# A change to a kernel

A Trainium2 kernel in raw Bass for eight cores. Each change is traced through the code before it is run; then its result is given, and at the end why.

## The inputs

From the reference program:

~~~python
D_MODEL = 1024
BATCH = 8
SEQ = 2048
DEPTH = 2
DEC_BATCH = 128
DEC_SEQ = 8
PAST_LEN = 16384
PAGE_SIZE = 128
N_MIXERS = 2
POOL_WINDOWS = (2, 4, 8, 16)
N_POOL_GROUPS = len(POOL_WINDOWS)
POOL_GROUP = D_MODEL // N_POOL_GROUPS
POOL_BUF = max(POOL_WINDOWS) - 1
CHUNK = 128
D_SGU = D_MODEL
N_SGU_GROUPS = 4
SGU_GROUP = D_SGU // N_SGU_GROUPS
D_FF = 4 * D_MODEL
EPS = 1e-6
N_POOL_LAYERS = (DEPTH + 1) // 2
N_SGU_LAYERS = DEPTH // 2
kernel_name = "pool_sgu_hybrid_decode_step"
def setup_inputs(seed: int = 0) -> dict:
    key = jax.random.key(seed)
    ks = jax.random.split(key, 24)
    f32 = jnp.float32
    nrm = lambda k, s, scale: jax.random.normal(k, s, f32) * scale
    return {
        "x_prompt": nrm(ks[0], (BATCH, SEQ, D_MODEL), 1.0),
        "x_sample": nrm(ks[1], (DEC_BATCH, DEC_SEQ, D_MODEL), 1.0),
        "c_prompt": nrm(ks[2], (BATCH, D_MODEL), 1.0),
        "c_sample": nrm(ks[3], (DEC_BATCH, D_MODEL), 1.0),
        "state_pool": nrm(ks[4], (N_POOL_LAYERS, DEC_BATCH, POOL_BUF, D_MODEL), 1.0),
        "norm_g": 1.0 + nrm(ks[5], (DEPTH, 2, D_MODEL), 0.05),
        "w_ada": nrm(ks[6], (DEPTH, D_MODEL, 6 * D_MODEL), 0.5 * D_MODEL ** -0.5),
        "b_ada": nrm(ks[7], (DEPTH, 6 * D_MODEL), 0.01),
        "w_pool": nrm(ks[8], (N_POOL_LAYERS, N_POOL_GROUPS, POOL_GROUP, POOL_GROUP), POOL_GROUP ** -0.5),
        "pool_scale": 1.0 + nrm(ks[9], (N_POOL_LAYERS, D_MODEL), 0.05),
        "sgu_w_in": nrm(ks[10], (N_SGU_LAYERS, D_MODEL, 2 * D_SGU), D_MODEL ** -0.5),
        "sgu_b_in": nrm(ks[11], (N_SGU_LAYERS, 2 * D_SGU), 0.01),
        "sgu_ln_g": 1.0 + nrm(ks[12], (N_SGU_LAYERS, D_SGU), 0.05),
        "sgu_ln_b": nrm(ks[13], (N_SGU_LAYERS, D_SGU), 0.01),
        "sgu_w_sp": nrm(ks[14], (N_SGU_LAYERS, N_SGU_GROUPS, CHUNK, CHUNK), CHUNK ** -0.5),
        "sgu_b_sp": 1.0 + nrm(ks[15], (N_SGU_LAYERS, N_SGU_GROUPS, CHUNK), 0.05),
        "sgu_w_out": nrm(ks[16], (N_SGU_LAYERS, D_SGU, D_MODEL), D_SGU ** -0.5),
        "mlp_w1": nrm(ks[17], (DEPTH, D_MODEL, D_FF), D_MODEL ** -0.5),
        "mlp_w2": nrm(ks[18], (DEPTH, D_FF, D_MODEL), D_FF ** -0.5),
        "final_g": 1.0 + nrm(ks[19], (D_MODEL,), 0.05),
    }
~~~

## The kernel

This version passes the check below. Parts that the changes do not touch are left out, as marked.

~~~python
import numpy as np
import concourse.bass as bass
import concourse.mybir as mybir
from concourse.bass_utils import run_bass_kernel_spmd
F32 = mybir.dt.float32
BF16 = mybir.dt.bfloat16
ALU = mybir.AluOpType
AF = mybir.ActivationFunctionType
D = 1024
NDC = 8
TP = 2048
TS = 128
T = TP + TS
NSEQ = 17
DFF = 4096
EPS = 1e-6
GR = [(0, 384), (384, 512), (896, 512), (1408, 384), (1792, 384)]
HW = T + 16 * len(GR)
SC = 2128
NRING = 7
NSQ = 9
GS = 5
RING = [(("ada", 0, 2), 0), (("ada", 0, 3), 1), (("wpool", 0, 0), 2), (("ada", 0, 4), 3), (("ada", 0, 5), 4),
# ... lines 24 to 34 left out
PIECES = [k for (k, s) in RING]
SLOT = dict(RING)
def pack_pieces(w_ada, w_pool, w_in, w_out, w1, w2):
    out = np.zeros((len(PIECES), 128, 4096), np.float32)
    src = {"ada": lambda l, a: w_ada[l][:, a * 512:(a + 1) * 512], "w1": lambda l, a: w1[l][:, a * 512:(a + 1) * 512],
           "w2": lambda l, a: w2[l][a * 512:(a + 1) * 512, :], "inu": lambda l, a: w_in[:, a * 512:(a + 1) * 512],
           "inv": lambda l, a: w_in[:, D + a * 512:D + (a + 1) * 512], "out": lambda l, a: w_out[:, a * 512:(a + 1) * 512],
           "wpool": lambda l, a: w_pool.reshape(1024, 256)}
    for i, (w, l, a) in enumerate(PIECES):
        blk = src[w](l, a)
        k = blk.shape[0] // 128
        m = blk.reshape(k, 128, blk.shape[1]).transpose(1, 0, 2).reshape(128, -1)
        out[i, :, 0:m.shape[1]] = m
    return out
class Signal:
    def __init__(self, nc, name, book, step=1):
        self.h = nc.alloc_semaphore(name)
        self.name = name
        self.book = book
        self.step = step
        self.n = 0
    def up(self, *key):
        self.n += self.step
        self.book[(self.name,) + key] = self.n
        return self.h
    def at(self, *key):
        if self.book["counted"]:
            return self.book[(self.name,) + key]
        return self.book.get((self.name,) + key, 1)
# ... lines 64 to 77 left out
def weave(na, nb):
    j = 0
    for i in range(na):
        yield 0, i
        while j < nb and (j + 1) * na <= (i + 1) * nb:
            yield 1, j
            j += 1
def steps(l):
    return [(b, g) for b in range((8, 2)[l]) for g in range(5)]
PAIRS = [(B, g) for B in range(1, 4) for g in ((4, 1, 2, 0, 3) if B == 3 else (4, 0, 1, 2, 3))]
PRODUCTS = {"P1": (0, 0), "P2": (0, 0), "P6": (0, 1), "P5": (1, 1), "P7": (1, 1), "P3": (0, 1), "P4": (1, 0)}
OPENS = ("P1", "P2", "P5")
CLOSES = ("P2", "P3", "P4")
INA = ("P1", "P6", "P7", "P4")
ASLOT = {}
# ... lines 93 to 97 left out
def build(book):
    nc = bass.Bass("TRN2", target_bir_lowering=False)
    def din(name, shape):
        return nc.dram_tensor(name, list(shape), F32, kind="ExternalInput")
    def dout(name, shape):
        return nc.dram_tensor(name, list(shape), F32, kind="ExternalOutput")
# ... lines 104 to 121 left out
    def sb(name, shape, dt):
        return nc.alloc_sbuf_tensor(name, list(shape), dt)
# ... lines 124 to 143 left out
    ps = [nc.alloc_psum_tensor("ps%d" % i, [128, 512], F32).ap() for i in range(8)]
    arb = arf.bitcast(BF16)
    sqf = sqt.bitcast(F32)
    def arF(lo, n):
        return arf[:, lo // 4:lo // 4 + n]
    def arB(lo, n):
        return arb[:, lo // 2:lo // 2 + n]
    def bcast(ap, *dims):
        return bass.AP(ap.tensor, ap.offset, [list(ap.ap[0])] + [list(d) for d in dims])
# ... lines 153 to 156 left out
    PSZ = 528 * 4 * 2
    WW, HH, H3, DS = V0, V0 + 4096, V0 + 9984, V0 + 14080
    GX = 6144
    VN, VPS, VBU, VFG, VBA, VLG, VLB, VCT, VRV, VCW = 0, 32, 40, 48, 56, 152, 160, 168, 304, 368
    ring.append(arB(BIAS, 4096))
    TSUM = 16384
    def vcol(c, n=1):
        return vecs[:, c:c + n]
    def mod_bc(l, v, dc0, ndc):
        base = modT[:, l, v, dc0, 1:2]
        if ndc == 1:
            return bcast(base, [1, 16], [0, 8])
        return bcast(base, [NSEQ, ndc], [1, 16], [0, 8])
    def mcol(l, v, dc):
        return modT[:, l, v, dc, 0:1]
    def hb(g):
        return GR[g][0] + 16 * (g + 1)
    def pv(key, b):
        return ring[SLOT[key]].rearrange("p (a b) -> p a b", b=b)
    def pool_w(kind, k):
        return ring[3].rearrange("p (q a b) -> p q a b", q=2, b=256)[:, kind, k, :]
    def poolsum(g):
        o2 = V0 + (g % 2) * 2 * PSZ
        o4 = o2 + PSZ
        return arB(o2, 4 * 528).rearrange("p (c t) -> p c t", t=528), arB(o4, 4 * 528).rearrange("p (c t) -> p c t", t=528)
    def ubuf(g):
        n = GR[g][1]
        return arB(8192 * (g % 2), 8 * n).rearrange("p (f t) -> p f t", t=n)
    def hidden(l, b, g):
        n = GR[min(g, 4)][1]
        if l == 1 and b > 1:
            off = 8192 * (PAIRS.index((b // 2, g)) % 2) + 8 * n * (b % 2)
        else:
            off = 4096 * ASLOT[l, b, g]
        return arB(off, 4 * n).rearrange("p (f t) -> p f t", t=n)
    def half(g):
        return (256 if g == 4 else GR[g][1]) // 2
    def hq(B, g, k, t):
        return hidden(1, 2 * B + k, g)[:, :, t * half(g):(t + 1) * half(g)]
    def tsum(g, i):
        return arB(TSUM + 2048 * (i - 2), 4 * half(g)).rearrange("p (f t) -> p f t", t=half(g))
    def wq(B, m, k):
        return pv(("w2", 1, 2 * B + k), 1024)[:, :, m * 512:(m + 1) * 512]
    def wsum(B, i):
        if B == 3:
            return {1: wq(2, 0, 0), 2: wq(2, 0, 1), 3: wq(2, 1, 0), 4: wq(2, 1, 1)}[i]
        flat = {1: sqt[:, 0:2048], 2: sqt[:, 2048:4096], 4: rst2.bitcast(BF16)}
        return wq(B, 1, 0) if i == 3 else flat[i].rearrange("p (f c) -> p f c", c=512)
    def factors(B, g, p):
        if p == "P1":
            return wq(B, 0, 0), hq(B, g, 0, 0)
        if p == "P2":
            return wq(B, 0, 1), hq(B, g, 1, 0)
        if p == "P3":
            return wsum(B, 4), hq(B, g, 1, 1)
        if p == "P4":
            return wq(B, 1, 1), tsum(g, 4)
        if p == "P5":
            return wsum(B, 1), hq(B, g, 0, 1)
        if p == "P6":
            return wsum(B, 2), tsum(g, 2)
        return wsum(B, 3), tsum(g, 3)
    def prbank(p, r):
        return (0 if p in INA else 2) + r // 2, 256 * (r % 2)
    def up_cols(l, b, g):
        if (l, b) == (0, 0) and g >= 4:
            return (hb(4), 256, 0) if g == 4 else (SC, 128, 256)
        return hb(g), GR[g][1], 0
    def cols(tag):
        if tag == "ms":
            return TP, 128
        if tag == "f3":
            return GR[3][0], 256
        if tag == "fr":
            return GR[3][0] + 256, 128
        if tag == "m4":
            return GR[4][0], 256
        return GR[int(tag[1])]
    SUMMED = ("g0", "g1", "g2", "g3", "n0", "g4", "n1", "n2", "f4", "f1")
    INBANK = SUMMED + ("f2", "f0", "f3", "fr")
    SHARED = {"f2": (6, 7), "f0": (4, 5, 6, 7)}
    RBUF = {"p0": 0, "p1": 1, "m0": 0, "p2": 1, "m1": 0, "m2": 1, "p3": 0, "p4": 1, "m3": 0, "m4": 1, "ms": 0,
            "n3": 1, "n4": 0, "f2": 1, "f0": 0}
    ACCUM = {t: i % 4 for i, t in enumerate(SUMMED)}
    NORMBANK = 7
    def sig(name):
        return Signal(nc, name, book)
    def dma(name):
        return Signal(nc, name, book, 16)
# ... lines 246 to 251 left out
    tail_out, last_out, new_out, y_out = dma("tail_out"), dma("last_out"), dma("new_out"), dma("y_out")
    v_out = {"P": dma("vP_out"), "S": dma("vS_out")}
    acc = sig("acc")
    silu_d = sig("silu_done")
# ... lines 256 to 261 left out
    relu_d = sig("relu_done")
    hid_d = sig("hidden_done")
    u_d = sig("u_done")
    v_d = sig("v_done")
# ... lines 266 to 268 left out
    mod_d = sig("mod_done")
    z_d = sig("z_done")
    sum_d = sig("poolsum_done")
    corr_d = sig("corr_done")
    aw_d = sig("aw_done")
    affv_d = sig("affine_dve")
    x_d = sig("x_done")
    st_d = sig("sample_scaled")
    zl_d = sig("zl_done")
    hist_d = sig("hist_done")
    smod_d = sig("sample_mod")
    tab_d = sig("table_done")
    lnst_d = sig("lnst_done")
    vn_d = sig("v_normed")
    mixb_d = sig("mix_biased")
    uv_d = sig("uv_done")
    vo_d = sig("v_scaled")
    y_d = sig("y_done")
    t_d = sig("hidden_summed")
    ws_d = sig("weights_summed")
    add_d = sig("squares_added")
    lnr_d = sig("ln_root")
    yp_d = sig("y_pool")
    def tensor(pe):
        held = [None] * 8
        turn, rota = [0], [list(range(7))]
        read = {}
        def bank(b, freed, *key):
            if held[b] is not None:
                was, k = held[b]
                pe.wait_ge(was.h, was.at(*k))
            held[b] = (freed, key)
            return ps[b]
        def next_bank(name, freed, *key):
            b = rota[0][turn[0] % len(rota[0])]
            turn[0] += 1
            book[("bank",) + name] = b
            return bank(b, freed, *key)
        def need_piece(key):
            s = ring_in[SLOT[key]]
            pe.wait_ge(s.h, s.at(key))
        def stat(tag):
            t0, n = cols(tag)
# ... lines 312 to 334 left out
        def ada(l, a):
            key = ("ada", l, a)
            p = next_bank(key, mod_d, l, a, "sum")
            need_piece(key)
            if (l, a) == (0, 2):
                pe.wait_ge(silu_d.h, silu_d.at("c"))
            for jj in range(4):
                for dc in range(NDC):
                    ins = pe.matmul(p[:, jj * 32:jj * 32 + NSEQ], pv(key, 512)[:, dc, jj * 128:(jj + 1) * 128], siluT[:, dc, :],
                                    start=(dc == 0), stop=(dc == 7))
            ins.then_inc(acc.up(*key), 1)
        def busy(k):
            b = rota[0][turn[0] % len(rota[0])]
            turn[0] += 1
            if held[b] is not None:
                was, kk = held[b]
                pe.wait_ge(was.h, was.at(*kk))
            held[b] = None
            for _ in range(k):
                pe.matmul(ps[b], ones, bcast(ones, [0, 4], [1, 128]), start=True, stop=True)
        def pm(g, dco):
            t0, n = GR[g][0], (GR[g][1] if g < 4 else 256)
            c0 = hb(g)
            P2, P4 = poolsum(g)
            gi, oc = dco // 2, dco % 2
            p = next_bank(("pm", g, dco), x_d, "pm", g, dco)
            lst = []
            for cc in range(2):
# ... lines 363 to 367 left out
                elif gi == 2:
                    srcs = [(0, P4[:, cc, 16 - s:16 - s + n]) for s in (0, 4)]
                else:
                    srcs = [(0, P2[:, 2 + cc, 16 - s:16 - s + n]) for s in (0, 8)]
# ... lines 372 to 393 left out
        def up(l, b, g, fc):
            key = ("w1", l, b)
            c0, n, a0 = up_cols(l, b, g)
            p = next_bank(("up", l, b, g, fc), relu_d, l, b, g, fc)
            if fc == 0:
                need_piece(key)
                if b == 0 and g == GS:
                    pe.wait_ge(smod_d.h, smod_d.at(0, 1, 2))
                elif b == 0 and l == 1 and g == 4:
                    pe.wait_ge(smod_d.h, smod_d.at(1, 1, 2))
            for dc in range(NDC):
                if b == 0 and fc == 0 and g < GS:
                    if l == 0 and dc % 2:
                        pe.wait_ge(affv_d.h, affv_d.at("m%d" % g, dc))
                    else:
                        pe.wait_ge(affa_d.h, affa_d.at("mn"[l] + "%d" % g, dc))
                ins = pe.matmul(p[:, 0:n], pv(key, 512)[:, dc, fc * 128:(fc + 1) * 128], hT[:, dc, c0:c0 + n],
                                start=(dc == 0), stop=(dc == 7))
            ins.then_inc(acc.up("up", l, b, g, fc), 1)
        def dn(l, b, g, dco, part=None):
# ... lines 414 to 425 left out
            for fc in range(4):
                if dco == 0:
                    pe.wait_ge(hid_d.h, hid_d.at(l, b, g, fc))
                ins = pe.matmul(p[:, 0:w], pv(key, 1024)[:, fc, dco * 128:(dco + 1) * 128], av[:, fc, a0:a0 + w],
                                start=(fc == 0), stop=(fc == 3))
            ins.then_inc(acc.up(*name), 1)
        def dn2(name, freed, B, g, dco, a0, w):
            p = next_bank(name, freed, *name)
            for k in range(2):
                key = ("w2", 1, 2 * B + k)
                if dco == 0:
                    need_piece(key)
                    pe.wait_ge(hid_d.h, hid_d.at(1, 2 * B + k, g, 3))
                for fc in range(4):
                    ins = pe.matmul(p[:, 0:w], pv(key, 1024)[:, fc, dco * 128:(dco + 1) * 128], hidden(1, 2 * B + k, g)[:, fc, a0:a0 + w],
                                    start=(k == 0 and fc == 0), stop=(k == 1 and fc == 3))
            ins.then_inc(acc.up(*name), 1)
        def ds(B, dco):
            dn2(("ds", B, GS, dco), st_d, B, 4, dco, 256, 128)
        def pr(B, g, p):
            n = half(g)
            W, H = factors(B, g, p)
            need_piece(("w2", 1, 2 * B))
            need_piece(("w2", 1, 2 * B + 1))
            if p in ("P1", "P2", "P3"):
                pe.wait_ge(hid_d.h, hid_d.at(1, 2 * B + (p != "P1"), g, 3))
            if p in ("P3", "P5", "P6", "P7"):
                pe.wait_ge(ws_d.h, ws_d.at(B, {"P3": 4, "P5": 1, "P6": 2, "P7": 3}[p]))
            if p in ("P4", "P5", "P6", "P7"):
                pe.wait_ge(t_d.h, t_d.at(B, g, {"P4": 4, "P5": 1, "P6": 2, "P7": 3}[p]))
            for r in range(4):
                b, c = prbank(p, r)
                if held[b] is not None:
                    was, k = held[b]
                    pe.wait_ge(was.h, was.at(*k))
                    held[b] = None
                if r % 2 == 0 and b in read:
                    pe.wait_ge(x_d.h, x_d.at(*read[b]))
                read[b] = ("pr", B, g, p, r)
                for fc in range(4):
                    ins = pe.matmul(ps[b][:, c:c + n], W[:, fc, r * 128:(r + 1) * 128], H[:, fc, :],
                                    start=(p in OPENS and r % 2 == 0 and fc == 0),
                                    stop=(p in CLOSES and r % 2 == 1 and fc == 3), skip_group_check=True)
                ins.then_inc(acc.up("pr", B, g, p, r), 1)
        def close_pr():
            for b in range(4):
                held[b] = (x_d, read[b])
        def sp(hf):
            p = next_bank(("sp", hf), st_d, "sp", hf)
            Ww = arB(WW, 2048).rearrange("p (a b) -> p a b", b=256)
            dS = arB(DS, 1024).rearrange("p (c t) -> p c t", t=128)
# ... lines 477 to 486 left out
        def tab():
            p = next_bank(("tab",), tab_d, "bias", 7)
            for gi in range(4):
                pe.wait_ge(tab_d.h, tab_d.at("wsp", gi))
                ins = pe.matmul(p[:, gi * 128:(gi + 1) * 128], ones, wsp[:, gi, 0, :], start=True, stop=True)
            ins.then_inc(acc.up("tab"), 1)
# ... lines 493 to 506 left out
        def gv(g, tt, hf):
            key = ("inv", 1, hf)
            c0 = hb(g) + tt * 128
            p = next_bank(("gv", g, tt, hf), v_d, g, tt, hf)
            if g == 0 and tt == 0:
                need_piece(key)
                s = binv_in
                pe.wait_ge(s.h, s.at("b"))
                pe.wait_ge(const_d.h, const_d.at("first"))
            for dc in range(NDC):
                pe.matmul(p, hT[:, dc, c0:c0 + 128], pv(key, 512)[:, dc, :], start=(dc == 0), stop=False)
            pe.matmul(p, first, binv[:, hf * 512:(hf + 1) * 512], start=False, stop=True).then_inc(acc.up("gv", g, tt, hf), 1)
        def mx(g, cc):
            t0, n = GR[g]
            p = next_bank(("mx", g, cc), uv_d, g, cc)
            for tt in range(n // 128):
                if cc == 0:
                    pe.wait_ge(vn_d.h, vn_d.at(g, tt))
                kk = 1 if t0 + tt * 128 >= TP else 0
                c0 = hb(g) + tt * 128
                ins = pe.matmul(p[:, tt * 128:(tt + 1) * 128], hT[:, cc, c0:c0 + 128], wsp[:, cc // 2, kk, :], start=True, stop=True)
            ins.then_inc(acc.up("mx", g, cc), 1)
# ... lines 529 to 541 left out
        def two(f, a, g, *js):
            for j in js:
                f(0, a, g, j)
# ... lines 545 to 715 left out
        for B, g in PAIRS[:-1]:
# ... lines 717 to 760 left out
    TILES = [(g, tt) for g in range(5) for tt in range(GR[g][1] // 128)]
    VTURN = TILES[:14] + ["smod"] + TILES[14:]
    def vslot(who):
        return V0 + 4096 * (VTURN.index(who) % 2)
    def scalar(act):
        slots = [None] * NSQ
        turn = [0]
        def claim(lo, hi, freed, *key):
            done = []
            for i in range(lo, hi):
                if slots[i] is not None and slots[i] not in done:
                    was, k = slots[i]
                    act.wait_ge(was.h, was.at(*k))
                    done.append(slots[i])
                slots[i] = (freed, key)
        def sq(tag, *dcs):
            t0, n = cols(tag)
            kind, g = tag[0], tag[1]
            for dc in dcs:
                if kind == "p":
                    if dc == 0:
                        s = x_in[int(g)]
                        act.wait_ge(s.h, s.at("x"))
                elif tag == "ms":
                    act.wait_ge(x_d.h, x_d.at("sp", dc // 4))
                elif kind == "m":
                    act.wait_ge(x_d.h, x_d.at("pm", int(g), dc))
                elif kind == "n":
                    act.wait_ge(x_d.h, x_d.at("ots" if g == "4" else "ot", int(g), dc))
                elif tag in ("f3", "fr"):
                    act.wait_ge(x_d.h, x_d.at("dn", 1, 7, 3, dc, "3r".index(g)))
                elif kind == "f":
                    act.wait_ge(x_d.h, x_d.at("pr", 3, int(g), "P3" if dc < 4 else "P4", dc % 4))
                    if g == "4":
                        act.wait_ge(x_d.h, x_d.at("dss", 3, GS, dc))
                elif g == "4":
                    act.wait_ge(x_d.h, x_d.at("dns", 0, 7, 4, dc))
                else:
                    act.wait_ge(x_d.h, x_d.at("dn", 0, 7, int(g), dc))
                if tag in SUMMED:
                    a = ACCUM[tag]
                    si = a if dc == 0 else (a + 1 + (dc - 1) % 3) % 4
                    claim(2 * si, 2 * si + 2, add_d, tag, dc or 7)
                    if dc == 7:
                        slots[8] = (acc, ("st", tag))
                    o = sqf[:, 512 * si:512 * si + n]
                else:
                    si = turn[0]
                    turn[0] = (si + 1) % NSQ
                    book[("sq", tag, dc)] = si
                    claim(si, si + 1, acc, "st", tag)
                    o = sqt[:, si * 512:si * 512 + n]
                act.activation(out=o, in_=xT[:, dc, t0:t0 + n], func=AF.Square).then_inc(sq_d.up(tag, dc), 1)
        rheld = [None, None]
        def root(tag):
            t0, n = cols(tag)
            p = ps[book.get(("bank", "st", tag), NORMBANK)][:, 0:n]
            act.wait_ge(acc.h, acc.at("st", tag))
            if tag == "p0":
                act.wait_ge(const_d.h, const_d.at("epsd"))
            o = p
            if tag in RBUF:
                ri = RBUF[tag]
                if rheld[ri] is not None:
                    was, k = rheld[ri]
                    act.wait_ge(was.h, was.at(*k))
                rheld[ri] = {"ms": (smod_d, (0, 1, 0)), "n4": (smod_d, (1, 1, 0))}.get(tag, (z_d, (tag, 3)))
                if tag not in SHARED:
                    o = rstd[ri][:, 0:n]
            act.activation(out=o, in_=p, func=AF.Ln, bias=epsd[:, 0:1], scale=1.0).then_inc(ln_d.up(tag), 1)
            act.wait_ge(ln_d.h, ln_d.at(tag))
            if tag in SHARED:
                act.activation(out=rstd[RBUF[tag]][:, 0:n], in_=p, func=AF.Exp, scale=-0.5).then_inc(rootc_d.up(tag), 1)
            act.activation(out=o, in_=o, func=AF.Exp, scale=-0.5).then_inc(root_d.up(tag), 1)
        def aff(tag, *dcs):
            g = int(tag[1])
            n = 256 if g == 4 else GR[g][1]
            l = int(tag[0] == "n")
            for dc in dcs:
                hs = hT[:, dc, hb(g):hb(g) + n]
                act.wait_ge(z_d.h, z_d.at(tag, dc // 2))
                if g == 0 and dc % 4 == 0:
                    act.wait_ge(mod_d.h, mod_d.at(l, 8 + dc // 4, "gain"))
                    act.wait_ge(mod_d.h, mod_d.at(l, 6 + dc // 4, "sum"))
                act.activation(out=hs, in_=hs, func=AF.Identity, bias=mcol(l, 3, dc), scale=mcol(l, 4, dc)).then_inc(affa_d.up(tag, dc), 1)
        def relu(l, b, g, fc):
# ... lines 847 to 849 left out
            if l == 1 and b > 1:
                i = -1
                if fc == 0 and b % 2 == 0:
                    j = PAIRS.index((b // 2, g))
                    act.wait_ge(acc.h, acc.at(*(("pr",) + PAIRS[j - 2] + ("P4", 3) if j > 1 else ("dn", 1, 1, 2 + 2 * j, 7))))
            else:
                i = steps(l).index((b, min(g, 4)))
# ... lines 857 to 866 left out
        def hid(l, b, g, fc):
            _, n, a0 = up_cols(l, b, g)
            av = hidden(l, b, g)[:, fc, a0:a0 + n]
            act.wait_ge(relu_d.h, relu_d.at(l, b, g, fc))
            act.activation(out=av, in_=av, func=AF.Square).then_inc(hid_d.up(l, b, g, fc), 1)
        def both(l, b, g, *fcs):
            for fc in fcs:
                relu(l, b, g, fc)
                hid(l, b, g, fc)
        def gelu_u(g, fc):
            n = GR[g][1]
            act.wait_ge(acc.h, acc.at("gu", g, fc))
            if fc == 0:
                act.wait_ge(acc.h, acc.at(*(("dn", 0, 7, 2 + 2 * g, 7) if g < 2 else ("ot", g - 2, 7))))
            act.activation(out=ubuf(g)[:, fc, :], in_=ps[book.get(("bank", "gu", g, fc), 0)][:, 0:n], func=AF.Gelu, bias=vcol(VBU + fc),
                           scale=1.0).then_inc(u_d.up(g, fc), 1)
# ... lines 883 to 895 left out
        def gain(tag, dc):
            t0, n = cols(tag)
            xs = xT[:, dc, t0:t0 + n]
            act.wait_ge(sq_d.h, sq_d.at(tag, dc))
            act.activation(out=xs, in_=xs, func=AF.Identity, scale=vcol(VFG + dc)).then_inc(gain_d.up(tag, dc), 1)
# ... lines 901 to 1031 left out
        for b, g in steps(1)[5:]:
            both(1, b, g, *range(4))
        for B, g in PAIRS[:-1]:
            for i in range(8):
                both(1, 2 * B + i // 4, g, i % 4)
# ... lines 1037 to 1044 left out
        sq("f2", *range(8))
        both(1, 7, 3, 0)
        root("f2")
        gain("f2", 6)
        both(1, 7, 3, 1)
        gain("f2", 7)
        sq("f0", 0, 1, 2)
        both(1, 7, 3, 2)
        sq("f0", 3, 4, 5)
        both(1, 7, 3, 3)
        sq("f0", 6, 7)
        gain("f0", 4)
        gain("f0", 5)
        root("f0")
        gain("f0", 6)
        gain("f0", 7)
        sq("f3", *range(8))
        sq("fr", 0)
        root("f3")
        sq("fr", *range(1, 8))
        root("fr")
    def vector(dve):
        pend = [None]
        def z(tag, *ds):
            t0, n = cols(tag)
            if int(tag[1]) == 4:
                n = 256
            R = ps[NORMBANK] if tag in INBANK else rstd[RBUF[tag]]
            c0 = hb(int(tag[1]))
            for d in ds:
                if d == 0:
                    dve.wait_ge(root_d.h, root_d.at(tag))
                dve.tensor_tensor(out=hT[:, 2 * d:2 * d + 2, c0:c0 + n], in0=xT[:, 2 * d:2 * d + 2, t0:t0 + n],
                                  in1=bcast(R[:, 0:n], [0, 2], [1, n]), op=ALU.mult).then_inc(z_d.up(tag, d), 1)
        def halo(g):
            n = GR[g][1]
            a, b = hb(g) + n - 16, hb(g + 1) - 16
            dve.wait_ge(z_d.h, z_d.at("p%d" % g, 3))
            dve.tensor_copy(out=hT[:, :, b:b + 16], in_=hT[:, :, a:a + 16]).then_inc(z_d.up("halo", g), 1)
        def aff(tag, *dcs):
            g = int(tag[1])
            n = 256 if g == 4 else GR[g][1]
            l, vA, vS = (0, 4, 3) if tag[0] == "m" else (1, 1, 0)
            for dc in dcs:
                hs = hT[:, dc, hb(g):hb(g) + n]
                dve.wait_ge(z_d.h, z_d.at(tag, dc // 2))
                if g == 0 and dc % 4 < 2:
                    dve.wait_ge(mod_d.h, mod_d.at(l, 2 * vA + dc // 4, "gain"))
                    dve.wait_ge(mod_d.h, mod_d.at(l, 2 * vS + dc // 4, "sum"))
                dve.tensor_scalar(out=hs, in0=hs, scalar1=mcol(l, vA, dc), scalar2=mcol(l, vS, dc), op0=ALU.mult,
                                  op1=ALU.add).then_inc(affv_d.up(tag, dc), 1)
        def psum(g, w):
            n = GR[g][1] if g < 4 else 256
            h0, ext = hb(g) - 16, n + 16
            P2, P4 = poolsum(g)
            if w == 2:
                if g >= 2:
# ... lines 1102 to 1108 left out
            elif w == 4:
                dve.wait_ge(sum_d.h, sum_d.at(g, 2))
                o, i0, i1 = P4[:, :, 3:ext], P2[:, :, 3:ext], P2[:, :, 1:ext - 2]
            else:
                dve.wait_ge(sum_d.h, sum_d.at(g, 4))
                o, i0, i1 = P2[:, 2:4, 7:ext], P4[:, 2:4, 7:ext], P4[:, 2:4, 3:ext - 4]
            dve.tensor_tensor(out=o, in0=i0, in1=i1, op=ALU.add).then_inc(sum_d.up(g, w), 1)
        def ada(l, a, what):
# ... lines 1117 to 1129 left out
        def ada_all(l, a):
            ada(l, a, "sum")
            if a // 2 in (1, 4) or (l, a // 2) == (0, 2):
                ada(l, a, "gain")
        def xpm(g, *dcos):
            t0, n = GR[g][0], (GR[g][1] if g < 4 else 256)
            for dco in dcos:
                xs = xT[:, dco, t0:t0 + n]
                p = ps[book.get(("bank", "pm", g, dco), 0)]
                dve.wait_ge(acc.h, acc.at("pm", g, dco))
                if g == 0 and dco % 4 == 0:
                    dve.wait_ge(mod_d.h, mod_d.at(0, 4 + dco // 4, "gain"))
                dve.scalar_tensor_tensor(out=xs, in0=p[:, 0:n], scalar=mcol(0, 2, dco), in1=xs, op0=ALU.mult,
                                         op1=ALU.add).then_inc(x_d.up("pm", g, dco), 1)
        stmp = [0]
        added = [None, None]
        def flush():
            if pend[0] is not None:
                done, name, dco, so = pend[0]
                pend[0] = None
                xs = xT[:, dco, TP:T]
                dve.wait_ge(st_d.h, st_d.at(*done))
                dve.tensor_tensor(out=xs, in0=xs, in1=arF(so, 128), op=ALU.add).then_inc(x_d.up(*name), 1)
        def resid(kind, l, vG, dco, g, *rest, part=None):
            name = (kind,) + rest + (g, dco) + (() if part is None else (part,))
            p = ps[book.get(("bank",) + name, 0)]
            t0, n = GR[min(g, 4)]
            s0 = 0
            if g == GS:
                n = 0
            elif g == 4:
                n = 256
                s0 = 256
                if (kind, rest) == ("dn", (0, 0)):
                    s0 = None
            else:
                s0 = None
            if part is not None:
                t0, n = ((t0, 256), (t0 + 256, 128))[part]
            dve.wait_ge(acc.h, acc.at(*name))
            if (kind, rest, g) in (("dn", (0, 0), 0), ("ot", (), 0), ("dn", (1, 0), 0)) and dco % 4 == 0:
                dve.wait_ge(mod_d.h, mod_d.at(l, 2 * vG + dco // 4, "sum"))
            if n:
                xs = xT[:, dco, t0:t0 + n]
                dve.scalar_tensor_tensor(out=xs, in0=p[:, 0:n], scalar=mcol(l, vG, dco), in1=xs, op0=ALU.mult,
                                         op1=ALU.add).then_inc(x_d.up(*name), 1)
            if s0 is not None:
                i = stmp[0]
                stmp[0] = 1 - i
                so = STMP + 512 * i
                if added[i] is not None:
                    dve.wait_ge(x_d.h, x_d.at(*added[i]))
                added[i] = (kind + "s",) + name[1:]
                dve.tensor_tensor(out=arF(so, 128).rearrange("p (b t) -> p b t", t=8), in0=p[:, s0:s0 + 128].rearrange("p (b t) -> p b t", t=8),
                                  in1=mod_bc(l, vG, dco, 1), op=ALU.mult).then_inc(st_d.up(*name), 1)
            flush()
            if s0 is not None:
                pend[0] = (name, (kind + "s",) + name[1:], dco, so)
        def xdn(l, b, g, *dcos, part=None):
            for dco in dcos:
                resid("dn", l, 5, dco, g, l, b, part=part)
            if g >= 4 and dcos[-1] == 7:
                flush()
        def tq(B, g):
            j = PAIRS.index((B, g))
            for k in range(2):
                dve.wait_ge(hid_d.h, hid_d.at(1, 2 * B + k, g, 3))
            if j == 0:
                for who in ("P", "S"):
                    dve.wait_ge(v_out[who].h, v_out[who].at("v"))
            def freed(p):
                if j:
                    dve.wait_ge(acc.h, acc.at("pr", *PAIRS[j - 1], p, 3))
            B11, B12, B21, B22 = hq(B, g, 0, 0), hq(B, g, 0, 1), hq(B, g, 1, 0), hq(B, g, 1, 1)
            freed("P7")
            dve.tensor_tensor(out=tsum(g, 3), in0=B22, in1=B12, op=ALU.subtract).then_inc(t_d.up(B, g, 3), 1)
            dve.wait_ge(t_d.h, t_d.at(B, g, 3))
            dve.tensor_tensor(out=B12, in0=B12, in1=B11, op=ALU.subtract).then_inc(t_d.up(B, g, 1), 1)
            freed("P6")
            dve.wait_ge(t_d.h, t_d.at(B, g, 1))
            dve.tensor_tensor(out=tsum(g, 2), in0=B22, in1=B12, op=ALU.subtract).then_inc(t_d.up(B, g, 2), 1)
            freed("P4")
            dve.wait_ge(t_d.h, t_d.at(B, g, 2))
            dve.tensor_tensor(out=tsum(g, 4), in0=B21, in1=tsum(g, 2), op=ALU.subtract).then_inc(t_d.up(B, g, 4), 1)
        def wsq(B, i):
            for k in range(2):
                s = ring_in[SLOT["w2", 1, 2 * B + k]]
                dve.wait_ge(s.h, s.at(("w2", 1, 2 * B + k)))
            if B == 1 and i == 1:
                dve.wait_ge(acc.h, acc.at("st", "n4"))
            if B == 1 and i == 4:
                dve.wait_ge(smod_d.h, smod_d.at(1, 1, 0))
                dve.wait_ge(z_d.h, z_d.at("n4", 3))
            if B == 2 and i != 3:
                dve.wait_ge(acc.h, acc.at("pr", 1, 3, {1: "P5", 2: "P6", 4: "P3"}[i], 3))
            if B == 3:
                dve.wait_ge(acc.h, acc.at("pr", 2, 3, {1: "P1", 2: "P2", 3: "P7", 4: "P4"}[i], 3))
            if B < 3 and i == 3:
                dve.wait_ge(acc.h, acc.at("ds", B, GS, 7))
            if i == 1:
                a, b, op = wq(B, 1, 0), wq(B, 1, 1), ALU.add
            elif i == 2:
                dve.wait_ge(ws_d.h, ws_d.at(B, 1))
                a, b, op = wsum(B, 1), wq(B, 0, 0), ALU.subtract
            elif i == 3:
                dve.wait_ge(ws_d.h, ws_d.at(B, 1))
                a, b, op = wq(B, 0, 0), wq(B, 1, 0), ALU.subtract
            else:
                dve.wait_ge(ws_d.h, ws_d.at(B, 2))
                a, b, op = wq(B, 0, 1), wsum(B, 2), ALU.subtract
            dve.tensor_tensor(out=wsum(B, i), in0=a, in1=b, op=op).then_inc(ws_d.up(B, i), 1)
        def xpr(B, g, p):
            n, (m, t) = half(g), PRODUCTS[p]
            t0 = GR[g][0] + t * n
            for r in range(4):
                b, c = prbank(p, r)
                dco = 4 * m + r
                xs = xT[:, dco, t0:t0 + n]
                dve.wait_ge(acc.h, acc.at("pr", B, g, p, r + 1 - r % 2))
                if p in ("P2", "P3", "P7"):
                    dve.wait_ge(x_d.h, x_d.at("pr", B, g, {"P2": "P1", "P3": "P6", "P7": "P5"}[p], r))
                dve.scalar_tensor_tensor(out=xs, in0=ps[b][:, c:c + n], scalar=mcol(1, 5, dco), in1=xs, op0=ALU.mult,
                                         op1=ALU.add).then_inc(x_d.up("pr", B, g, p, r), 1)
        def xds(B):
            for dco in range(8):
                resid("ds", 1, 5, dco, GS, B)
            flush()
        def smod(l, k, i):
# ... lines 1258 to 1261 left out
            if i == 0:
                R = R1s if tag == "g4" else (rstd[RBUF[tag]][:, 0:128] if tag == "ms" else rstd[RBUF[tag]][:, 256:384])
# ... lines 1264 to 1316 left out
        def histd(gi):
            dve.wait_ge(hist_d.h, hist_d.at("w%d" % (2 << gi)))
            dve.scalar_tensor_tensor(out=dSf[:, gi * 32:(gi + 1) * 32, :], in0=dSf[:, gi * 32:(gi + 1) * 32, :], scalar=1.0 / (2 << gi),
                                     in1=Hf[:, gi * 32:(gi + 1) * 32, 15:23], op0=ALU.mult, op1=ALU.subtract).then_inc(hist_d.up("d", gi), 1)
        def spx():
            for hf in range(2):
# ... lines 1323 to 1333 left out
        def vtile(g, tt):
            k = TILES.index((g, tt))
            L = lnst[k % 2]
            off = vslot((g, tt))
# ... lines 1338 to 1346 left out
        def vnorm(g, tt):
            k = TILES.index((g, tt))
            L = lnst[k % 2]
            vf = arF(vslot((g, tt)), 1024)
# ... lines 1351 to 1353 left out
            dve.tensor_scalar(out=hT[:, :, c0:c0 + 128], in0=vf.rearrange("p (c t) -> p c t", t=128), scalar1=L[:, 12:13], scalar2=L[:, 15:16],
                              op0=ALU.subtract, op1=ALU.mult).then_inc(vn_d.up(g, tt), 1)
            if k >= 15:
                dve.wait_ge(vn_d.h, vn_d.at(g, tt))
                dve.tensor_scalar(out=vf, in0=vf, scalar1=L[:, 12:13], scalar2=L[:, 15:16], op0=ALU.subtract,
                                  op1=ALU.mult).then_inc(vo_d.up("f", k - 15), 1)
        def mixb(g, cc):
            npr = GR[g][1] if g < 4 else 256
            p = ps[book.get(("bank", "mx", g, cc), 0)]
            dve.wait_ge(acc.h, acc.at("mx", g, cc))
            if (g, cc) == (0, 0):
                dve.wait_ge(tab_d.h, tab_d.at("bias", 7))
            ins = dve.scalar_tensor_tensor(out=p[:, 0:npr].rearrange("p (a b) -> p a b", b=128), in0=p[:, 0:npr].rearrange("p (a b) -> p a b", b=128),
                                           scalar=vcol(VLG + cc), in1=bcast(bias[:, cc, :], [0, npr // 128], [1, 128]), op0=ALU.mult, op1=ALU.add)
            if g == 4:
                ins = dve.scalar_tensor_tensor(out=p[:, 256:384].rearrange("p (a b) -> p a b", b=8), in0=p[:, 256:384].rearrange("p (a b) -> p a b", b=8),
                                               scalar=vcol(VLG + cc), in1=bcast(bias[:, cc, :], [0, 16], [1, 8]), op0=ALU.mult, op1=ALU.add)
            ins.then_inc(mixb_d.up(g, cc), 1)
        def mixu(g, cc):
            n = GR[g][1]
            uv = ubuf(g)[:, cc, :]
            dve.wait_ge(u_d.h, u_d.at(g, cc))
            dve.wait_ge(mixb_d.h, mixb_d.at(g, cc))
            dve.tensor_tensor(out=uv, in0=ps[book.get(("bank", "mx", g, cc), 0)][:, 0:n], in1=uv, op=ALU.mult).then_inc(uv_d.up(g, cc), 1)
        def xot(g, *dcos):
            for dco in dcos:
                resid("ot", 1, 2, dco, g)
            if g == 4 and dcos[-1] == 7:
                flush()
        def y(tag, *dcs):
            t0, n = cols(tag)
            for dc in dcs:
                xs = xT[:, dc, t0:t0 + n]
                dve.wait_ge(root_d.h, root_d.at(tag))
                dve.scalar_tensor_tensor(out=xs, in0=xs, scalar=vcol(VFG + dc), in1=ps[book.get(("bank", "st", tag), NORMBANK)][:, 0:n], op0=ALU.mult,
                                         op1=ALU.mult).then_inc(y_d.up(tag, dc), 1)
        def vout(hf, k, what):
            vh = arF(vslot(TILES[15 + k]) + hf * 2048, 512)
            if what == "mul":
                dve.wait_ge(gain_in.h, gain_in.at(hf))
                dve.wait_ge(vo_d.h, vo_d.at("f", k))
                dve.tensor_tensor(out=vh, in0=vh, in1=arF(GX, 512), op=ALU.mult).then_inc(vo_d.up("mul", hf, k), 1)
            else:
                dve.wait_ge(shift_in.h, shift_in.at(hf))
                dve.wait_ge(vo_d.h, vo_d.at("mul", hf, k))
                dve.tensor_tensor(out=vh, in0=vh, in1=arF(BINV, 512), op=ALU.add).then_inc(vo_d.up("add", hf, k), 1)
# ... lines 1400 to 1421 left out
        P2, P4 = poolsum(0)
        dve.tensor_tensor(out=Cc[:, 4:6, :], in0=P4[:, 0:2, 16:32], in1=P4[:, 0:2, 12:28], op=ALU.add).then_inc(corr_d.up(8), 1)
        dve.wait_ge(sum_d.h, sum_d.at(0, 8))
        dve.tensor_tensor(out=Cc[:, 6:8, :], in0=P2[:, 2:4, 16:32], in1=P2[:, 2:4, 8:24], op=ALU.add).then_inc(corr_d.up(16), 1)
# ... lines 1426 to 1631 left out
        smod(1, 1, 0)
        xdn(1, 0, 0, 6)
        smod(1, 1, 1)
        xdn(1, 0, 0, 7)
        smod(1, 1, 2)
        for k in range(2):
            vout(1, k, "mul")
        for k in range(2):
            vout(1, k, "add")
        xdn(1, 0, 1, *range(8))
        for g in (2, 3):
            xdn(1, 0, g, *range(8))
        prev = (0, 4)
        for b, g in steps(1)[5:]:
            for d in range(8):
                xdn(1, prev[0], prev[1], d)
                if (b, g) == (1, 2) and d in (1, 3, 5):
                    wsq(1, {1: 1, 3: 2, 5: 4}[d])
            prev = (b, g)
        xdn(1, 1, 4, *range(8))
        for B, g in PAIRS[:-1]:
            tq(B, g)
            if g == 4:
                xds(B)
                if B < 3:
                    wsq(B, 3)
            for p in PRODUCTS:
                xpr(B, g, p)
                if g == 3 and B == 1 and p in ("P7", "P3", "P4"):
                    wsq(2, {"P7": 1, "P3": 2, "P4": 4}[p])
                if g == 3 and B == 2 and p in ("P5", "P7", "P3", "P4"):
                    wsq(3, {"P5": 1, "P7": 2, "P3": 3, "P4": 4}[p])
                if (B, g) == (3, 2) and p in ("P7", "P3"):
                    y("f4", *((0, 1, 2, 3) if p == "P7" else (4, 5, 6, 7)))
                if (B, g) == (3, 0) and p in ("P7", "P3"):
                    y("f1", *((0, 1, 2, 3) if p == "P7" else (4, 5, 6, 7)))
        y("f2", *range(6))
        xdn(1, 7, 3, 0, 1, 2, part=0)
        y("f0", 0)
        xdn(1, 7, 3, 3, 4, 5, 6, 7, part=0)
        xdn(1, 7, 3, *range(8), part=1)
        y("f0", 1, 2, 3)
        y("f3", *range(8))
        y("fr", *range(8))
    def gpsimd(pool):
        slot_of = {}
        def load_x(g):
            t0, n = GR[g]
            pool.dma_start(out=xT[:, :, t0:t0 + n], in_=d_xp.ap()[:, 8 * t0:8 * t0 + 8 * n].rearrange("p (c t) -> p c t", t=n)).then_inc(x_in[g].up("x"), 16)
        def load(*keys):
            for key in keys:
                s = SLOT[key]
                if key == ("w1", 1, 3):
                    pool.wait_ge(smod_d.h, smod_d.at(1, 1, 2))
                    pool.wait_ge(vo_d.h, vo_d.at("add", 1, 1))
                    pool.wait_ge(acc.h, acc.at("mx", 4, 7))
                if s in slot_of:
                    was = slot_of[s]
                    if key == ("w2", 0, 1):
                        pool.wait_ge(acc.h, acc.at("pm", 4, 7))
                    elif was[0] == "wpool":
                        pool.wait_ge(poolw_d.h, poolw_d.at(7, 1))
                    else:
                        pool.wait_ge(acc.h, acc.at(*last_reader(was)))
                slot_of[s] = key
                i = PIECES.index(key)
                if key[0] == "wpool":
                    ins = pool.dma_start(out=ring[s].bitcast(F32), in_=d_wp.ap())
                else:
                    ins = pool.dma_start(out=ring[s], in_=d_wpk.ap()[i])
                ins.then_inc(ring_in[s].up(key), 16)
        def add(tag, *dcs):
            t0, n = cols(tag)
            a = ACCUM[tag]
            fa = sqf[:, 512 * a:512 * a + n]
            for dc in dcs:
                si = (a + 1 + (dc - 1) % 3) % 4
                pool.wait_ge(sq_d.h, sq_d.at(tag, dc))
                if dc > 1:
                    pool.wait_ge(add_d.h, add_d.at(tag, dc - 1))
                o = fa
                if dc == 7:
                    o = sqt[:, 4096:4096 + n]
                    i = SUMMED.index(tag)
                    if i:
                        pool.wait_ge(acc.h, acc.at("st", SUMMED[i - 1]))
                    if tag == "f4":
                        pool.wait_ge(acc.h, acc.at("st", "n4"))
                pool.tensor_tensor(out=o, in0=fa, in1=sqf[:, 512 * si:512 * si + n], op=ALU.add).then_inc(add_d.up(tag, dc), 1)
        def lnr(g, tt):
            L = lnst[TILES.index((g, tt)) % 2]
            pool.wait_ge(lnst_d.h, lnst_d.at(g, tt, "e"))
            pool.tensor_tensor(out=L[:, 15:16], in0=L[:, 14:15], in1=mhalf, op=ALU.pow).then_inc(lnr_d.up(g, tt), 1)
        def yp(tag, dc):
            t0, n = cols(tag)
            xs = xT[:, dc, t0:t0 + n]
            pool.wait_ge(gain_d.h, gain_d.at(tag, dc))
            pool.wait_ge(rootc_d.h, rootc_d.at(tag))
            pool.tensor_tensor(out=xs, in0=xs, in1=rstd[RBUF[tag]][:, 0:n], op=ALU.mult).then_inc(yp_d.up(tag, dc), 1)
        load_x(0)
        load_x(1)
        load(*PIECES[0:5])
        load_x(2)
        load(*PIECES[5:10])
        load_x(3)
        load_x(4)
        load(*PIECES[10:17])
        pool.wait_ge(acc.h, acc.at("pm", 4, 7))
        pool.dma_start(out=arB(WW, 2048), in_=d_wp.ap()).then_inc(poolw_in.up("w"), 16)
        pool.dma_start(out=arB(HH, 2944), in_=d_spT.ap()).then_inc(hist_in.up("h"), 16)
        load(*PIECES[17:29])
        pool.wait_ge(acc.h, acc.at("sp", 1))
        pool.dma_start(out=binv, in_=bass.AP(d_binv, 0, [[0, 128], [1, 1024]])).then_inc(binv_in.up("b"), 16)
        load(*PIECES[29:45])
        add("g0", *range(1, 8))
        pool.wait_ge(const_d.h, const_d.at("mhalf"))
        add("g1", *range(1, 8))
        load(("out", 1, 0))
        add("g2", *range(1, 7))
        load(("out", 1, 1))
        add("g2", 7)
        for tt in range(3):
            lnr(0, tt)
        for g in range(1, 5):
            if g < 3:
                add("g%d" % (g + 2), *range(1, 8))
            if g == 4:
                load(*PIECES[47:49])
            for tt in range(GR[g][1] // 128):
                lnr(g, tt)
            if g < 4:
                add("n%d" % (g - 1), *range(1, 8))
        load(*PIECES[49:])
        add("f4", *range(1, 8))
        add("f1", *range(1, 8))
        for dc in (6, 7):
            yp("f2", dc)
        for dc in (4, 5, 6, 7):
            yp("f0", dc)
    def sync(sp):
        sp.dma_start(out=vecs, in_=d_vecs.ap()).then_inc(vec_in.up("v"), 16)
        sp.dma_start(out=o_npsa.ap(), in_=d_spt.ap()).then_inc(tail_out.up("t"), 16)
        sp.wait_ge(zl_d.h, zl_d.at("s"))
        sp.dma_start(out=o_npp.ap(), in_=zl[:, :, 1:16]).then_inc(last_out.up("l"), 16)
        sp.wait_ge(hist_d.h, hist_d.at("s"))
        sp.dma_start(out=o_npsb.ap(), in_=arF(H3, 1024)).then_inc(new_out.up("h"), 16)
        sp.wait_ge(smod_d.h, smod_d.at(0, 1, 2))
        sp.wait_ge(x_d.h, x_d.at("sp", 1))
        sp.wait_ge(new_out.h, new_out.at("h"))
        sp.dma_start(out=arF(V0, 1024).rearrange("p (g k t) -> p g k t", g=4, k=2), in_=d_wsp.ap()).then_inc(wsp_in.up("w"), 16)
        sp.dma_start(out=arF(V0 + 4096, 256).rearrange("p (k t) -> p k t", k=2), in_=d_msk.ap()).then_inc(msk_in.up("m"), 16)
        sp.dma_start(out=arF(BIAS, 1024), in_=bass.AP(d_bsp, 0, [[0, 128], [1, 1024]])).then_inc(bsp_in.up("b"), 16)
        sp.wait_ge(acc.h, acc.at("ot", 2, 7))
        sp.wait_ge(acc.h, acc.at("gv", 4, 2, 1))
# ... lines 1786 to 1790 left out
        sp.wait_ge(vo_d.h, vo_d.at("add", 1, 1))
        for k, (o, who) in enumerate(((o_vP, "P"), (o_vS, "S"))):
            sp.dma_start(out=o.ap(), in_=arF(vslot(TILES[15 + k]), 1024)).then_inc(v_out[who].up("v"), 16)
        for tag in ("f4", "f1", "f2", "f0", "f3", "fr"):
            t0, n = cols(tag)
# ... lines 1796 to 1804 left out
        sp.wait_ge(last_out.h, last_out.at("l"))
        sp.wait_ge(v_out["P"].h, v_out["P"].at("v"))
        sp.wait_ge(v_out["S"].h, v_out["S"].at("v"))
        sp.wait_ge(y_out.h, y_out.at("fr", 6))
    with nc.Block() as block:
# ... lines 1810 to 1815 left out
def build_program():
    book = {"counted": False}
    build(book)
    book["counted"] = True
    return build(book)
_CACHE = {}
def kernel(x_prompt, x_sample, c_prompt, c_sample, state_pool, norm_g, w_ada, b_ada, w_pool, pool_scale,
# ... lines 1823 to 1843 left out
    for gi in range(4):
        wsp_pack[:, gi, 0, :] = sgu_w_sp[0, gi].T
        wsp_pack[:, gi, 1, :] = np.tile(sgu_w_sp[0, gi][:8, :8].T, (16, 16))
        bsp_pack[0, gi * 256:(gi + 1) * 256] = np.tile(sgu_b_sp[0, gi], 2)
# ... lines 1848 to 1873 left out
    R = res.results
# ... lines 1875 to 1890 left out
~~~

## The check

Each version is built for the chip and then run in the instruction-level simulator with its race detector on. The run must end, and the outputs must be finite and agree with the reference within bounds. A version can fail by a data race, a semaphore race, a deadlock, NaN or inf, wrong values, a read of memory that it has not written, or a refusal by the build. The simulator fills memory that was never written with NaN and refuses most reads of bytes that still belong to an earlier tile.

## Change 1, to the kernel above

~~~diff
--- before.py
+++ after.py
@@ -287,6 +287,7 @@
     t_d = sig("hidden_summed")
     ws_d = sig("weights_summed")
     add_d = sig("squares_added")
+    tp_d = sig("hidden_summed_pool")
     lnr_d = sig("ln_root")
     yp_d = sig("y_pool")
     def tensor(pe):
@@ -452,7 +453,8 @@
             if p in ("P3", "P5", "P6", "P7"):
                 pe.wait_ge(ws_d.h, ws_d.at(B, {"P3": 4, "P5": 1, "P6": 2, "P7": 3}[p]))
             if p in ("P4", "P5", "P6", "P7"):
-                pe.wait_ge(t_d.h, t_d.at(B, g, {"P4": 4, "P5": 1, "P6": 2, "P7": 3}[p]))
+                s = t_d if B == 3 else tp_d
+                pe.wait_ge(s.h, s.at(B, g, {"P4": 4, "P5": 1, "P6": 2, "P7": 3}[p]))
             for r in range(4):
                 b, c = prbank(p, r)
                 if held[b] is not None:
@@ -1063,6 +1065,27 @@
         root("f3")
         sq("fr", *range(1, 8))
         root("fr")
+    def hidden_sums(eng, done, B, g):
+        j = PAIRS.index((B, g))
+        for k in range(2):
+            eng.wait_ge(hid_d.h, hid_d.at(1, 2 * B + k, g, 3))
+        if j == 0:
+            for who in ("P", "S"):
+                eng.wait_ge(v_out[who].h, v_out[who].at("v"))
+        def freed(p):
+            if j:
+                eng.wait_ge(acc.h, acc.at("pr", *PAIRS[j - 1], p, 3))
+        B11, B12, B21, B22 = hq(B, g, 0, 0), hq(B, g, 0, 1), hq(B, g, 1, 0), hq(B, g, 1, 1)
+        freed("P7")
+        eng.tensor_tensor(out=tsum(g, 3), in0=B22, in1=B12, op=ALU.subtract).then_inc(done.up(B, g, 3), 1)
+        eng.wait_ge(done.h, done.at(B, g, 3))
+        eng.tensor_tensor(out=B12, in0=B12, in1=B11, op=ALU.subtract).then_inc(done.up(B, g, 1), 1)
+        freed("P6")
+        eng.wait_ge(done.h, done.at(B, g, 1))
+        eng.tensor_tensor(out=tsum(g, 2), in0=B22, in1=B12, op=ALU.subtract).then_inc(done.up(B, g, 2), 1)
+        freed("P4")
+        eng.wait_ge(done.h, done.at(B, g, 2))
+        eng.tensor_tensor(out=tsum(g, 4), in0=B21, in1=tsum(g, 2), op=ALU.subtract).then_inc(done.up(B, g, 4), 1)
     def vector(dve):
         pend = [None]
         def z(tag, *ds):
@@ -1190,27 +1213,6 @@
                 resid("dn", l, 5, dco, g, l, b, part=part)
             if g >= 4 and dcos[-1] == 7:
                 flush()
-        def tq(B, g):
-            j = PAIRS.index((B, g))
-            for k in range(2):
-                dve.wait_ge(hid_d.h, hid_d.at(1, 2 * B + k, g, 3))
-            if j == 0:
-                for who in ("P", "S"):
-                    dve.wait_ge(v_out[who].h, v_out[who].at("v"))
-            def freed(p):
-                if j:
-                    dve.wait_ge(acc.h, acc.at("pr", *PAIRS[j - 1], p, 3))
-            B11, B12, B21, B22 = hq(B, g, 0, 0), hq(B, g, 0, 1), hq(B, g, 1, 0), hq(B, g, 1, 1)
-            freed("P7")
-            dve.tensor_tensor(out=tsum(g, 3), in0=B22, in1=B12, op=ALU.subtract).then_inc(t_d.up(B, g, 3), 1)
-            dve.wait_ge(t_d.h, t_d.at(B, g, 3))
-            dve.tensor_tensor(out=B12, in0=B12, in1=B11, op=ALU.subtract).then_inc(t_d.up(B, g, 1), 1)
-            freed("P6")
-            dve.wait_ge(t_d.h, t_d.at(B, g, 1))
-            dve.tensor_tensor(out=tsum(g, 2), in0=B22, in1=B12, op=ALU.subtract).then_inc(t_d.up(B, g, 2), 1)
-            freed("P4")
-            dve.wait_ge(t_d.h, t_d.at(B, g, 2))
-            dve.tensor_tensor(out=tsum(g, 4), in0=B21, in1=tsum(g, 2), op=ALU.subtract).then_inc(t_d.up(B, g, 4), 1)
         def wsq(B, i):
             for k in range(2):
                 s = ring_in[SLOT["w2", 1, 2 * B + k]]
@@ -1650,7 +1652,8 @@
             prev = (b, g)
         xdn(1, 1, 4, *range(8))
         for B, g in PAIRS[:-1]:
-            tq(B, g)
+            if B == 3:
+                hidden_sums(dve, t_d, B, g)
             if g == 4:
                 xds(B)
                 if B < 3:
@@ -1761,7 +1764,15 @@
                 lnr(g, tt)
             if g < 4:
                 add("n%d" % (g - 1), *range(1, 8))
-        load(*PIECES[49:])
+        load(*PIECES[49:58])
+        for B, g in PAIRS[:10]:
+            if (B, g) == (1, 3):
+                load(*PIECES[58:60])
+            if (B, g) == (2, 4):
+                load(*PIECES[60:62])
+            if (B, g) == (2, 3):
+                load(PIECES[62])
+            hidden_sums(pool, tp_d, B, g)
         add("f4", *range(1, 8))
         add("f1", *range(1, 8))
         for dc in (6, 7):
~~~

### Trace

1. The diff, hunk by hunk.
 - A new semaphore `tp_d`, one step per increment.
 - In `pr`, the wait of P4, P5, P6 and P7 goes to `tp_d` for B = 1, 2 and to `t_d` for B = 3.
 - `tq` becomes `hidden_sums(eng, done, B, g)` with the same four subtractions over `hq` and `tsum` and the same waits, `dve` and `t_d` being replaced by parameters.
 - The vector stream calls it for B == 3 only.
 - The Pool stream loads PIECES 49..57, then runs ten pairs, with loads of 58..59, 60..61 and 62 placed before (1,3), (2,4) and (2,3).

2. Counting. `PAIRS[:10]` is B = 1 in order 4,0,1,2,3 and B = 2 in the same order. Pair j gives `tp_d` values 4j+1 (sum 3), 4j+2 (sum 1), 4j+3 (sum 2), 4j+4 (sum 4): 1..4 at first, 37..40 for j = 9. `t_d` now counts only (3,4), (3,1), (3,2), (3,0): 1..16. In `pr`, `s = t_d if B == 3 else tp_d` selects the stream that makes each key. The last pair, (3,3), is outside both loops and was outside the former one.

3. Operand rules. The four operations are two-input bf16 subtractions wholly in the arena, which is SBUF. The Trainium skill's GPSIMD page bars PSUM; none of these touches PSUM. Shapes match: `hq` and `tsum` are both [128, 4, half(g)], at most 4·256 bf16 = 2048 bytes, equal to the `TSUM` spacing. No space is added.

4. Pool following Pool. The GPSIMD page warns that successive Pool instructions are no barrier between cores. Within a pair, `eng.wait_ge(done.h, ...)` stands between sum 3 and the in-place B12, between B12 and sum 2, and between sum 2 and sum 4. Across pairs, sum 4 of j reads `tsum(2)` and sum 3 of j+1 follows with only `freed("P7")`. It writes `tsum(3)` at bytes 18432..20479, while sum 4 touches 16384..18431 and 20480..22527: disjoint. The next write of `tsum(2)` waits for value 4j+6, which on one counter cannot arrive before 4j+4. Its increments all come from one engine's queue.

5. Do readers on PE release the buffers? P7 reads `tsum(3)`, P6 `tsum(2)`, P4 `tsum(4)`; each rewrite has its `freed`. For j = 1 these are P7, P6 and P4 of (1,4). P5 reads the rewritten B12 and waits for sum 1. P1, P2 and P3 read B11, B21 and B22, which are not rewritten.

6. Can ScalarE overwrite a hidden buffer while Pool still reads it? Pair j reuses the buffer of j−2. At `fc == 0`, `relu` waits for `pr` of `PAIRS[j - 2]`, P4, r 3. P4 waited for sum 4 of j−2, the last Pool access. Example: (1,1), j = 2, waits for (1,4)'s P4, thus `tp_d` at 4. Closed. The lower side is closed by the `hid_d` wait for fc 3 of both k.

7. The hand-over from Pool to VectorE at j = 10. DVE's `hidden_sums(dve, t_d, 3, 4)` waits on `t_d`, which says nothing of Pool. It rewrites `tsum(2)` after `freed("P6")`, yet Pool's sum 4 of (2,3) reads `tsum(2)` after P6 could be done. But DVE has first gone through `xpr(2, 3, "P4")`, whose wait on `acc` for P4, r 3 follows PE's wait for `tp_d` at 40. That orders it.

8. What did the removed place on DVE give implicitly? `tq(1,4)` came after `xdn(1, 1, 4, *range(8))`, hence after PE's last `dn(1,1,4,7)`. Pool has no such predecessor printed by name. Could `tsum` at 16384..22527 cover a hidden slot still read by `dn(1,1,3)` or `dn(1,1,4)`? `ASLOT` is left out. `relu` lets pair 0 (bytes 0..8191) start after `dn(1,1,2,7)` and pair 1 (8192..16383) after `dn(1,1,4,7)`, which fits the last two steps lying in slots 2 and 3, below 16384. The loads before the pairs also probably wait for a reader of the layer-1 b = 1 weights. The V tiles are covered by the `v_out` waits retained for j == 0. No printed line shows an overlap.

9. Deadlock by Pool order. Pool now sits in a chain: load, sums, PE, ScalarE, PE. Sizes of the input sets give 63 pieces (24 ada, 1 wpool, 16 w1, 16 w2, 6 others), so 62 is the last. If the pieces of layer 1 run from 47 in pairs of w1 and w2, 51..54 serve B = 1, 55..58 B = 2 and 59..62 B = 3. With seven slots, 51..57 can sit together once `dn(1,1)` is done, so 49..57 need no sum from Pool. The exact slots and `last_reader` are left out.

10. The later loads under that reading. 58 and 59 take slots of w1 for B = 1, last read by `up` of (1,3); ScalarE's relu there needs P4 of (1,1), whose sums Pool has already issued. 60 and 61 take w2 of B = 1, released by (1,3)'s P4, whose sums precede them. 62 takes a w1 slot of B = 2, released by `up` at (2,3), needing only (2,1)'s P4. No arc leads back to a later Pool item, and the three placements match these release points exactly. DVE's `wsq(2, 1)` needs the second w2 of B = 2 during (1,3), after load 58 is issued.

11. Other Pool work. `add("f4")` and `yp` come after the ten pairs, and f4's squares come after (3,4)'s products, so none of Pool's sums depends on them. The last `n3` add is earlier than the loads, as formerly.

12. DVE neighbours. `xpr` waits on `acc` and its own `x_d`; `wsq` waits on `ws_d` and weights. Neither reads `tsum` or B12, so neither needs the sums themselves, and with their own waits removing the sums likely takes no needed wait from them.

13. Weighing. No certain fault emerges. The riskiest access is Pool's first `tsum` writing and reading across engines; it is closed by the retained `hid_d` and `v_out` waits together with PE's `tp_d` wait. What remains is a possible cycle through left-out slots, or an unseen arena overlap at j = 0. The forecast is a pass.

Verdict before the run: it passes the check (chance of passing: 81 in 100).

### Result

The version passed the check. It also gave the right result on a Trainium2 chip.

## Why change 1 passed

A near version deadlocked:

~~~text
DeadlockException: Deadlock detected!
simulate(): machine quiescent with 5 timeline(s) still parked — deadlock:
  Core 0: PE waits for PL, PL waits for DVE, DVE waits for PE.
  Core 0: PE is stuck at I-7401 (EventSemaphore, just before kernel.py:466): hidden_summed (Sem160) is 1 and must be >= 19. PL I-17112 (TensorTensor, kernel.py:1080) would add 1, but comes 1 instruction after I-17111, where PL is stuck; 54 more instructions would add to it.
[cut]
~~~

From that version to this one:

~~~diff
--- before.py
+++ after.py
@@ -288,4 +288,5 @@
     ws_d = sig("weights_summed")
     add_d = sig("squares_added")
+    tp_d = sig("hidden_summed_pool")
     lnr_d = sig("ln_root")
     yp_d = sig("y_pool")
@@ -453,5 +454,6 @@
                 pe.wait_ge(ws_d.h, ws_d.at(B, {"P3": 4, "P5": 1, "P6": 2, "P7": 3}[p]))
             if p in ("P4", "P5", "P6", "P7"):
-                pe.wait_ge(t_d.h, t_d.at(B, g, {"P4": 4, "P5": 1, "P6": 2, "P7": 3}[p]))
+                s = t_d if B == 3 else tp_d
+                pe.wait_ge(s.h, s.at(B, g, {"P4": 4, "P5": 1, "P6": 2, "P7": 3}[p]))
             for r in range(4):
                 b, c = prbank(p, r)
@@ -1064,5 +1066,5 @@
         sq("fr", *range(1, 8))
         root("fr")
-    def hidden_sums(eng, B, g):
+    def hidden_sums(eng, done, B, g):
         j = PAIRS.index((B, g))
         for k in range(2):
@@ -1076,13 +1078,13 @@
         B11, B12, B21, B22 = hq(B, g, 0, 0), hq(B, g, 0, 1), hq(B, g, 1, 0), hq(B, g, 1, 1)
         freed("P7")
-        eng.tensor_tensor(out=tsum(g, 3), in0=B22, in1=B12, op=ALU.subtract).then_inc(t_d.up(B, g, 3), 1)
-        eng.wait_ge(t_d.h, t_d.at(B, g, 3))
-        eng.tensor_tensor(out=B12, in0=B12, in1=B11, op=ALU.subtract).then_inc(t_d.up(B, g, 1), 1)
+        eng.tensor_tensor(out=tsum(g, 3), in0=B22, in1=B12, op=ALU.subtract).then_inc(done.up(B, g, 3), 1)
+        eng.wait_ge(done.h, done.at(B, g, 3))
+        eng.tensor_tensor(out=B12, in0=B12, in1=B11, op=ALU.subtract).then_inc(done.up(B, g, 1), 1)
         freed("P6")
-        eng.wait_ge(t_d.h, t_d.at(B, g, 1))
-        eng.tensor_tensor(out=tsum(g, 2), in0=B22, in1=B12, op=ALU.subtract).then_inc(t_d.up(B, g, 2), 1)
+        eng.wait_ge(done.h, done.at(B, g, 1))
+        eng.tensor_tensor(out=tsum(g, 2), in0=B22, in1=B12, op=ALU.subtract).then_inc(done.up(B, g, 2), 1)
         freed("P4")
-        eng.wait_ge(t_d.h, t_d.at(B, g, 2))
-        eng.tensor_tensor(out=tsum(g, 4), in0=B21, in1=tsum(g, 2), op=ALU.subtract).then_inc(t_d.up(B, g, 4), 1)
+        eng.wait_ge(done.h, done.at(B, g, 2))
+        eng.tensor_tensor(out=tsum(g, 4), in0=B21, in1=tsum(g, 2), op=ALU.subtract).then_inc(done.up(B, g, 4), 1)
     def vector(dve):
         pend = [None]
@@ -1652,5 +1654,5 @@
         for B, g in PAIRS[:-1]:
             if B == 3:
-                hidden_sums(dve, B, g)
+                hidden_sums(dve, t_d, B, g)
             if g == 4:
                 xds(B)
@@ -1771,5 +1773,5 @@
             if (B, g) == (2, 3):
                 load(PIECES[62])
-            hidden_sums(pool, B, g)
+            hidden_sums(pool, tp_d, B, g)
         add("f4", *range(1, 8))
         add("f1", *range(1, 8))
~~~

The easiest place to break was the hidden-sum counter, since two engines now make the sums. `up` does `self.n += self.step` and books the total in the order in which the code is emitted; `at` returns that total, whichever engine increments first at run time. The rule comes from the code, and the message confirms it: numbers booked on one counter presume one run-time order.

In the near version both engines raised `t_d`. Sixteen DVE sums for B = 3 were booked first, so Pool's first pair got 17 (sum 3), 18 (sum 1), 19 (sum 2). PE's first such wait, P6 of (1,4), needs sum 2: the message's `must be >= 19`. Pool's sum 3 made the value 1. Pool is stuck one instruction before its next sum, the B12 update at kernel.py:1080, and the only instruction between the two sums is the wait for 17. The count agrees: 1 + 1 + 54 = 56 = 16 + 40. The sixteen DVE increments stand behind `xpr` waits on PE, and PE waits for Pool.

Here `tp_d`, passed as `done`, counts Pool's sums 1 to 40, `t_d` counts DVE's 1 to 16, and `s = t_d if B == 3 else tp_d` sends each PE wait to the right one. The kernel before the change had all sums on DVE, so emission order was execution order. The chip run also gave the right result.

The trace in hindsight. Step 2 decided it, with step 4's remark that the increments come from one engine's queue; the danger of one shared counter was not put as a question. Step 4, "with only `freed("P7")`": two `hid_d` waits also precede sum 3. Step 11, "The last `n3` add": Pool's loop adds n0, n1, n2, and n3 is not in `SUMMED`. Step 12, "`wsq` waits on `ws_d` and weights": it also waits on `acc`, and for B = 1 on `smod_d` and `z_d`. Step 8 rests on the left-out `ASLOT`. Steps 9 and 10 guess the piece order, slots and `last_reader`; "match these release points exactly" has no printed support, and "seven slots" takes `NRING` alone, though `ring.append(arB(BIAS, 4096))` adds an entry to a list whose start is left out. The pass settles that, in the simulator, neither a harmful overlap nor a load cycle occurred; the chip result agrees.

To carry over. When part of a sequence of increments moves to another engine and wait values are booked in emission order, check that each counter is still raised by one engine in that order, and that each waiter picks the counter its producer raises.
